# A change to a kernel

A Trainium2 kernel in raw Bass. Each change is traced through the code before it is run; then its result is given, and at the end why.

## The inputs

From the reference program:

~~~python
D_MODEL = 1024
BATCH = 1
SEQ = 256
DEPTH = 2
HEAD_DIM = 64
N_HEADS_TOTAL = D_MODEL // HEAD_DIM
N_SB_HEADS = N_HEADS_TOTAL // 4
DIL_GROUPS = ((128, 1), (512, 4), (2048, 16))
N_DIL_GROUPS = len(DIL_GROUPS)
HEADS_PER_GROUP = (N_HEADS_TOTAL - N_SB_HEADS) // N_DIL_GROUPS
N_DIL_HEADS = HEADS_PER_GROUP * N_DIL_GROUPS
D_DIL = N_DIL_HEADS * HEAD_DIM
D_DIL_OUT = HEADS_PER_GROUP * HEAD_DIM
D_SB = N_SB_HEADS * HEAD_DIM
D_IN = 3 * D_DIL + 3 * D_SB + 2 * D_MODEL
D_FF = 128 * ((8 * D_MODEL // 3 + 127) // 128)
ROPE_THETA = 500000.0
ROPE_DIM = HEAD_DIM // 4
Q_BLOCK = 128
RMS_EPS = 1e-6
ROPE_THETA_2 = 10000.0
NORM_EPS = 1e-6
NEG = -1e30
BRANCH_W = D_MODEL // 2
N_BRANCH = 4
NSA_HEADS = BRANCH_W // HEAD_DIM
NSA_KV = 2
NSA_R = NSA_HEADS // NSA_KV
CMP_LEN = 32
CMP_STRIDE = 16
CMP_HIDDEN = 256
SEL_LEN = 64
SEL_TOPK = 16
NSA_WINDOW = 512
SEL_Q_CHUNK = 32
FORCE_BONUS = 1e3
SWA_HEADS = BRANCH_W // HEAD_DIM
SWA_KV = 2
SWA_R = SWA_HEADS // SWA_KV
def setup_inputs(seed=0):
    out = dict(first_inputs(seed))
    for name, value in second_inputs(seed + 1).items():
        if name != "x":
            out[name + "_2"] = value
    return out
def setup_inputs(seed=0):
    import zlib
    import numpy as np
    out = dict(_drawn_inputs(seed))
    spreads = {}
    factors = {'swa_sinks_2': 5.754, 'conv_b_2': 4.17, 'conv_ln_b_2': 8.0, 'ffn_conv_b_2': 4.95}
    for name, (base, spread) in spreads.items():
        noise = np.random.default_rng([zlib.crc32(name.encode()), seed]).standard_normal(out[name].shape)
        drawn = base * np.exp(spread * noise) if base else spread * noise
        out[name] = jnp.asarray(drawn.astype(out[name].dtype))
    for name, factor in factors.items():
        out[name] = (out[name] * factor).astype(out[name].dtype)
    return out
~~~

## The kernel

This version passes the check below. Parts that the changes do not touch are left out, as marked.

~~~python
import numpy as np
import concourse.bass as bass
from concourse import mybir
from contextlib import ExitStack
F32 = mybir.dt.float32
F32R = mybir.dt.float32r
ALU = mybir.AluOpType
ACT = mybir.ActivationFunctionType
AX = mybir.AxisListType
P = 128
SEQ = 256
TT = SEQ // P
D = 1024
KC = D // P
DH = 64
# ... lines 16 to 18 left out
BIG = 1e30
QSCALE = DH ** -0.5
ARENA = 12656
UNIT = 2048
UC = UNIT // KC
RING = 3
# ... lines 25 to 30 left out
M2_Q, M2_CMP, M2_SLC, M2_WIN, M2_CONV, M2_POOL, M2_DKV, M2_DQ, M2_AG, M2_W1, M2_GATE, M2_OUT, M2_END = (
# ... lines 32 to 38 left out
NSA_H = 8
SWA_JOBS = NSA_H // 2
KVH = 2
GRP = NSA_H // KVH
CMP_LEN, CMP_STRIDE, CMP_HID = 32, 16, 256
NCMP = (SEQ - CMP_LEN) // CMP_STRIDE + 1
CP = 16
# ... lines 46 to 50 left out
CONV_PAD = CONVW - 1
POOL_PAD = 16
POOL_WINDOWS = (2, 4, 8, 16)
NBR = 4
BRC = 4
# ... lines 56 to 59 left out
C_CONVB, C_LNG, C_LNB, C_POOLS, C_POS = 120, 128, 136, 144, 152
# ... lines 61 to 66 left out
JOBS = SWA_JOBS + NSA_H
CMP_AT = 19
POOL_AT = 13
CONV_FROM = 10
LN_AT = 31
BRANCH_ORDER = (2, 3, 1, 0)
FILLS = M2_W1 + NBR * 8
# ... lines 74 to 118 left out
def shape_consts():
    q, k = np.arange(SEQ)[:, None], np.arange(SEQ)[None, :]
    def tiles(ok):
        add = np.where(ok, 0.0, BIG).astype(np.float32)
# ... lines 123 to 144 left out
    return (np.eye(P, dtype=np.float32), np.ascontiguousarray(c1, np.float32), np.ascontiguousarray(c2, np.float32))
def hybrid_network(nc, A, ident_in, c1_in, c2_in, out):
    with ExitStack() as ctx:
# ... lines 148 to 153 left out
        def view(buf, **dims):
            names = " ".join(dims)
            return buf.rearrange(f"p ({names}) -> p {names}", **dims)
        raw = view(sb("raw", RING * UNIT), s=RING, n=UNIT)
        whi = view(sb("whi", RING * UNIT, F32R), s=RING, n=UNIT)
        wlo = view(sb("wlo", RING * UNIT, F32R), s=RING, n=UNIT)
# ... lines 160 to 162 left out
        hhi = view(sb("hhi", KC * SEQ, F32R), c=KC, t=SEQ)
        phase(1)
        hlo = view(sb("hlo", KC * SEQ, F32R), c=KC, t=SEQ)
# ... lines 166 to 182 left out
        ident = sb("ident", P)
# ... lines 184 to 192 left out
        rstd_b = rstd[:, 0:SEQ]
# ... lines 194 to 210 left out
        assert sum(x.shape[1] for x in m1.values()) <= ARENA - len(PAR_TILES) * P
# ... lines 212 to 216 left out
        mn1, den1, rec1 = (view(m1[x], b=2, t=TT) for x in ("mn", "den", "rec"))
# ... lines 218 to 220 left out
        m2 = carve([("mixed", KC * SEQ), ("qa", BRC * SEQ), ("qr", BRC * SEQ), ("dqr", BRC * SEQ), ("kd", 3 * KVH * SEQ),
                    ("vt", 3 * TT * P), ("s", 2 * 2 * 3 * P), ("pt", 2 * 3 * P), ("cpad", BRC * (CONV_PAD + SEQ)),
                    ("w2", 2 * DH), ("sinks", NSA_H), ("ghid", 2 * 2 * KVH * CP), ("kc", 2 * KVH * CP), ("hid", 2 * CMP_HID), ("vb", P),
                    ("sc", TT * P), ("ptc", TT * P), ("ga", TT * 3 * NSA_H), ("mnc", 16), ("denc", 16), ("recc", 16),
# ... lines 225 to 231 stand in the diff
        ln_std, ln_rstd = m2["dqr"][:, 0:SEQ], m2["dqr"][:, SEQ:2 * SEQ]
        gated_tmp = view(m2["dqr"][:, 2 * SEQ:], c=2, t=SEQ)
        kd = view(m2["kd"], k=3, g=KVH, t=SEQ)
        vt = view(m2["vt"], k=3, t=TT, n=P)
        s2 = view(m2["s"], b=2, i=2, n=3 * P)
        ktmp = view(m2["s"][:, 0:3 * SEQ], k=3, t=SEQ)
        cmp_kv = view(m2["s"][:, 3 * SEQ:5 * SEQ], v=2, t=SEQ)
        pt2 = view(m2["pt"], i=2, n=3 * P)
        pool_w = view(m2["pt"][:, 0:4 * P], g=4, n=P)
        cpad = view(m2["cpad"], c=BRC, t=CONV_PAD + SEQ)
        blkf = view(sq.rearrange("p c t -> p (c t)")[:, 0:2 * CJ * 2 * NCMP], v=2, j=CJ, g=KVH, n=NCMP)
        blk_hi, blk_lo = (x.rearrange("p b c t -> p b (c t)")[:, :, 0:CJ * 2 * NCMP] for x in (hidhi, hidlo))
        conv_acc = sq
        w2v = view(m2["w2"], m=2, d=DH)
        w2k = view(m2["ptc"], m=2, copy=2, d=DH)
        neg_sinks = m2["sinks"]
# ... lines 248 to 253 stand in the diff
        ga = view(m2["ga"], t=TT, n=3 * NSA_H)
        mnc, denc, recc = m2["mnc"], m2["denc"], m2["recc"]
        mn2, den2, rec2, dsk, es = (view(m2[x], b=2, t=TT, i=2) for x in ("mn", "den", "rec", "dsk", "es"))
        fix16 = m2["fix"]
        pool_flat = gates.rearrange("p c t -> p (c t)")
        PW = POOL_PAD + SEQ
        pool_u, pool_a, pool_b = (view(pool_flat[:, i * 4 * PW:(i + 1) * 4 * PW], g=4, t=PW) for i in range(3))
# ... lines 261 to 275 left out
        cos2, sin2 = (table(C2_AT, x, SEQ).unsqueeze(1).broadcast_to([P, 2, SEQ]) for x in ("cos", "sin"))
# ... lines 277 to 302 left out
        def bank(b, a=0, n=512):
            return ps[:, b, a:a + n]
# ... lines 305 to 309 left out
        hi_ready = sems("hi_ready", RING)
        lo_ready = sems("lo_ready", RING)
        used = sems("used", RING)
        x_in_0, x_in_1, gain_in, first_in, first_hi, first_lo = (
            sem(n) for n in ("x_in_0", "x_in_1", "gain_in", "first_in", "first_hi", "first_lo"))
        par_in, ident_in_s, c1_in_s, c2_in_s, out_s = (sem(n) for n in ("par_in", "ident_in", "c1_in", "c2_in", "out_s"))
# ... lines 316 to 346 left out
        def gate_unit_at(k, i):
            return M2_GATE + 6 * k + i
        def branch_units(k):
            return gate_unit_at(k, 4), gate_unit_at(k, 5)
        first_of, second_of = ({branch_units(k)[n]: k for k in range(NBR)} for n in range(2))
        def fill_of(i, dp=0):
            if i < M2_W1:
# ... lines 354 to 365 stand in the diff
        job_turned = {score_unit(j) + 3: j for j in range(JOBS)}
        job_done = {score_unit(j) + 4: j for j in range(JOBS)}
        ROPES = [x for x in TURNS if x[1] != "cmp"]
        ROPE_OF_Q = [n for n, x in enumerate(ROPES) if x[1] == "q"]
        ROPE_OF_K = [n for n, x in enumerate(ROPES) if x[1] == "k"]
        def mn_steps(l, j):
            return l * (4 * SWA_JOBS + 2 * NSA_H) + 2 * j + 2 * min(j, SWA_JOBS)
        def p_steps(l, j):
            return l * (4 * JOBS + SWA_JOBS) + 4 * j + min(j, SWA_JOBS)
        def rec_steps(l, j):
            return 2 * (l * JOBS + j)
        def uses1(l, s):
            return l * (L1_UNITS // RING) + s // RING
        def uses2(l, s):
            return DEPTH * (L1_UNITS // RING) + l * (L2_UNITS // RING) + s // RING
        @block.sync
        def _(sp):
            def load(slot, n, uses, src):
                sp.wait_ge(lo_ready[slot], uses)
# ... lines 385 to 425 left out
            for l in range(0, DEPTH):
# ... lines 427 to 432 left out
                for v in range(2):
                    for part in range(2):
                        src = A["nsa_cmp_w1_2"][bass.ds(l, 1), v, part * D:(part + 1) * D, :]
                        load(s % RING, UNIT, uses2(l, s), src.rearrange("a (j p) c -> p (a j) c", p=P))
                        s += 1
                for n in BRANCH_ORDER:
                    for i in range(4):
                        if n:
                            src = cols(A["w_gate_2"], l, n * D + i * UC)
                        else:
                            src = A["w_gate_2"].rearrange("l (k p) c -> (l k) p c", p=P)[bass.ds(l * KC, KC), :, i * UC:(i + 1) * UC] \
# ... lines 444 to 446 left out
                    for i in range(2):
                        w = A["w_branch_2"].rearrange("l n d c -> (l n d) c")
                        src = w[bass.ds(l * (NBR * BRC * P) + (n * BRC * P + i * UC), UC), :]
# ... lines 450 to 459 left out
        def _(pe):
            def mm3(o, w_hi, w_lo, m_hi, m_lo, start, stop):
                pe.matmul(o, w_hi, m_hi, start=start, stop=False, skip_group_check=True)
                pe.matmul(o, w_hi, m_lo, start=False, stop=False, skip_group_check=True)
                return pe.matmul(o, w_lo, m_hi, start=False, stop=stop, skip_group_check=True)
# ... lines 465 to 518 left out
            def project_tokens(slot, c0, n, width, o):
                for t in range(TT):
                    for k in range(KC):
                        c = k * width + c0
                        tok = slice(t * P, (t + 1) * P)
                        pe.matmul(o[:, t, :], hhi[:, k, tok], whi[:, slot, c:c + n], start=(k == 0), stop=False)
                        pe.matmul(o[:, t, :], hlo[:, k, tok], whi[:, slot, c:c + n], start=False, stop=False)
                        last = pe.matmul(o[:, t, :], hhi[:, k, tok], wlo[:, slot, c:c + n], start=False,
                                         stop=(k == KC - 1))
                return last
# ... lines 529 to 575 left out
            def out_proj(uses, s, y_ready, y_before, m=None):
                kc = 0
                for n in OUT_CHUNKS:
# ... lines 579 to 581 left out
                    final = kc + n == KC
# ... lines 583 to 634 left out
            def mixer1(l):
# ... lines 636 to 648 left out
                def scores(hs):
# ... lines 650 to 652 left out
                    for g in range(NG):
                        h = g * G1_HEADS + hs
                        lane = slice((h % 2) * DH, (h % 2) * DH + DH)
# ... lines 656 to 659 left out
                def attend(hs):
# ... lines 661 to 671 left out
                    def times_v(g):
# ... lines 673 to 675 left out
                        lane = slice((hs % 2) * DH, (hs % 2) * DH + DH)
# ... lines 677 to 687 left out
                def sb_scores():
                    pe.wait_ge(s_taken, (l + 1) * 2 * G1_HEADS)
                    for half in range(2):
                        if half:
                            pe.wait_ge(sb_z, l * 2 + 1)
                        lane = slice(half * DH, half * DH + DH)
# ... lines 694 to 706 left out
                def sb_times_v():
                    pe.wait_ge(sb_wm, l * 2 + 2)
                    for i in range(SBH):
                        lane = slice((i % 2) * DH, (i % 2) * DH + DH)
# ... lines 711 to 765 left out
            def mixer2(l):
# ... lines 767 to 769 left out
                def fill(i, dp=0):
                    f = fill_of(i, dp)
                    if f >= 2:
                        pe.wait_ge(taken2, l * FILLS + f - 1)
                    return f % 2
                def turn(n, kind, k):
                    unit = TURNS[n][0]
                    pe.wait_ge(taken2, l * FILLS + unit)
                    pe.wait_ge(rot2_taken, l * len(ROPES) + sum(x[1] != "cmp" for x in TURNS[:n]))
                    if n and TURNS[n - 1][1] == "cmp":
                        pe.wait_ge(blk_ready, (l + 1) * BLK_STEPS)
                    if kind == "q":
                        src = qa[:, 2 * k:2 * k + 2, :] if k < 2 else dqr[:, 2 * k - 4:2 * k - 2, :]
                        last = pe.matmul(bank(4), rot2, src, start=True, stop=True)
                    else:
                        for b, m, src in ((3, dup, ktmp[:, k, :]), (4, rotdup, ktmp[:, k, :])) if kind == "k" else \
                                ((3, dup, cmp_kv[:, 0, :]), (4, dup, cmp_kv[:, 1, :])):
                            for g in range(KVH):
                                last = pe.matmul(bank(b, g * SEQ, SEQ), m[:, g, :], src, start=True, stop=True)
                    last.then_inc(rot2_done, 1)
                def scores(j):
                    if j == 0:
                        pe.wait_ge(rope2_done, (l + 1) * len(ROPES) - 1)
                    else:
# ... lines 794 to 806 stand in the diff
                    if j == 0:
                        pe.wait_ge(pool_lo, (l + 1) * BRC)
                    for i in range(2):
                        src = s2[:, j % 2, i, :]
                        for n in range(3):
                            last = pe.transpose(bank(5 + i, n * P, P), src[:, n * P:(n + 1) * P], ident)
                    last.then_inc(t2_done, 1)
# ... lines 814 to 835 stand in the diff
                    if i == M2_W1:
                        pe.wait_ge(rot2_taken, (l + 1) * len(ROPES))
                        pe.wait_ge(blk_split, (l + 1) * 2)
                    slot = i % RING
                    unit_ready(slot, u(i))
                    o = bank(4, v * CMP_HID, CMP_HID)[0:KVH * NCMP, :]
                    for jl in range(CJ // 2):
                        j = part * (CJ // 2) + jl
# ... lines 844 to 846 left out
                    last.then_inc(used[slot], 1)
# ... lines 848 to 884 left out
                def branch(k):
# ... lines 886 to 895 left out
                    for dp in range(KC // 2):
                        b = fill(ia, dp)
                        for i in range(2):
                            c = 2 * dp + i
                            for kc in range(BRC):
# ... lines 901 to 904 left out
                                if dp == KC // 2 - 1 and i == 1 and kc % 2:
                                    last.then_inc(used[slot], 1)
# ... lines 907 to 912 left out
                for i in range(2, M2_OUT):
# ... lines 914 to 917 left out
                    elif M2_W1 <= i < M2_GATE:
                        compress(i)
                    else:
                        b = fill(i)
# ... lines 922 to 929 stand in the diff
                                turn(0, *TURNS[0][1:])
                            if i in K_UNITS:
                                last = project_tokens(slot, P, P, UC, bank(b, SEQ, SEQ).rearrange("p (t n) -> p t n", t=TT))
                            else:
                                last = project(slot, 1, bank(b, SEQ, SEQ))
                            last.then_inc(used[slot], 1)
# ... lines 936 to 941 stand in the diff
                        scores(job_scored[i])
                    if i == CMP_AT:
                        hidden_turn()
                    if i == CMP_AT + 1:
# ... lines 946 to 950 left out
                    if i == LN_AT:
                        pe.wait_ge(conv_step, (l + 1) * CONVW * BRC)
# ... lines 953 to 966 left out
            pe.wait_ge(c2_in_s, 16)
# ... lines 968 to 979 left out
        def _(act):
# ... lines 981 to 1139 left out
            def gate_unit(l, i):
                act.wait_ge(unit_taken, l * M1_PROJ + i + 1)
                part = gates[:, 2 * (i - M1_GATE):2 * (i - M1_GATE) + 2, :]
# ... lines 1143 to 1202 left out
            def mixer2(l):
# ... lines 1204 to 1206 left out
                def probabilities(j):
                    n = l * JOBS + j
                    b = j % 2
                    act.wait_ge(mn2_step, mn_steps(l, j + 1))
                    for i in range(2):
                        for t, part in ((0, slice(0, P)), (1, slice(P, 3 * P))):
                            x = s2[:, b, i, part]
                            act.activation(x, x, ACT.Exp, bias=mn2[:, b, t, i:i + 1], scale=-1.0,
# ... lines 1215 to 1220 stand in the diff
                def out_hi(j):
                    n = sorted(OUTPUTS).index(j)
                    buf, c = OUTPUTS[j]
                    act.wait_ge(pv2_done, l * JOBS + j + 1)
                    if j >= SWA_JOBS:
                        act.wait_ge(used[branch_units(1)[1] % RING], uses2(l, branch_units(1)[1]) + 1)
                    act.activation(brhi[:, buf, c:c + 2, :], bank(7), ACT.Copy).then_inc(ob2_hi, 1)
                for v, dst in ((0, w2k[:, :, 0, :]), (0, w2k[:, :, 1, :]), (1, w2v)):
                    src = A["nsa_cmp_w2_2"][bass.ds(l, 1), v]
                    act.dma_start(dst, src.rearrange("a (m p) d -> p (a m) d", p=P)).then_inc(small_in, 16)
                act.dma_start(pool_w, A["pool_w_2"][bass.ds(l, 1)].rearrange("a g c d -> c (a g) d")).then_inc(small_in, 16)
                act.dma_start(neg_sinks, A["swa_sinks_2"][bass.ds(l, 1), :].broadcast_to([P, NSA_H])).then_inc(small_in, 16)
                if l == 0:
                    final_norm(lambda: next_split(0))
                else:
# ... lines 1236 to 1241 stand in the diff
                    if i - 1 in job_turned:
                        turned(job_turned[i - 1])
                    if i - 1 in job_done and job_done[i - 1] in OUTPUTS:
                        out_hi(job_done[i - 1])
                    if i in first_of:
                        k = first_of[i]
                        for dp in range(KC // 2):
                            act.wait_ge(taken2, l * FILLS + fill_of(gate_unit_at(k, dp)) + 1)
                            x = gate_buf[:, k % 2, 2 * dp:2 * dp + 2, :]
                            act.activation(x, x, ACT.Tanh, scale=0.5).then_inc(gates_on, 1)
                    if not joint and i:
                        next_split(i)
                    if i == 5:
                        for v in range(2):
                            act.wait_ge(blk_ready, l * BLK_STEPS + (v + 1) * BLK_STEPS // 2)
                            act.activation(blk_hi[:, v, :], blkf[:, v, :, :, :].rearrange("p j g n -> p (j g n)"), ACT.Copy) \
                                .then_inc(blk_hi_done, 1)
                    if i == M2_CONV + 4:
# ... lines 1260 to 1268 stand in the diff
                            act.activation(brhi[:, 0, g, :], bank(5 + g // 2, (g % 2) * SEQ, SEQ), ACT.Copy,
                                           scale=par_col(C_POOLS + BRC * l + g)).then_inc(pool_hi, 1)
                    if i == CMP_AT:
                        act.wait_ge(used[(CMP_AT - 1) % RING], uses2(l, CMP_AT - 1) + 1)
                        act.activation(hid_tok[0:KVH * NCMP, :], bank(4)[0:KVH * NCMP, :], ACT.Gelu_apprx_tanh).then_inc(gelu_done, 1)
                    if i == CMP_AT + 1:
                        act.wait_ge(hid_turned, l + 1)
                        act.activation(ghid.rearrange("p v m g n -> p (v m) g n")[:, :, :, 0:NCMP],
                                       bank(4, 0, P).rearrange("p (x n) -> p x n", x=4)[:, :, 0:KVH * NCMP]
                                       .rearrange("p x (g n) -> p x g n", g=KVH), ACT.Copy).then_inc(gelu_done, 1)
                        act.wait_ge(gelu_done, l * 3 + 2)
                        act.wait_ge(pads, l * 3 + 2)
                        act.activation(hid_rep, ghid[:, 1, :, :, :].rearrange("p m g n -> p m (g n)").unsqueeze(2)
                                       .broadcast_to([P, 2, GRP, KVH * CP]), ACT.Copy).then_inc(gelu_done, 1)
                    if i == CMP_AT + 3:
                        act.wait_ge(sc_step, l * SC_STEPS + 4)
                        act.activation(sc, sc, ACT.Exp, scale=-1.0).then_inc(sc_exp, 1)
# ... lines 1286 to 1290 left out
                    if i == LN_AT + 2:
                        act.wait_ge(ln_var, l + 1)
                        act.activation(ln_std, bank(4, SEQ, SEQ), ACT.Sqrt, scale=2.0, bias=eps_col).then_inc(ln_stdd, 1)
# ... lines 1294 to 1300 left out
                    if joint:
                        if second_of[i] == NBR - 1:
                            for c in range(KC // 2):
                                act.wait_ge(y2_done, l * (KC // 2) + c + 1)
                                act.activation(hhi[:, 2 * c:2 * c + 2, :], mixed2[:, 2 * c:2 * c + 2, :], ACT.Copy,
                                               scale=0.5).then_inc(y2_hi, 1)
# ... lines 1307 to 1322 left out
        def _(pool):
# ... lines 1324 to 1343 left out
            def mixer1(l):
# ... lines 1345 to 1352 left out
                for hs in range(G1_HEADS):
                    n = l * G1_HEADS + hs
                    pool.wait_ge(rec_done, n + 1)
                    for t, part in ((1, s1[:, hs % 2, 0:NG * SEQ]), (0, s1[:, hs % 2, NG * SEQ:])):
                        rec = rec1[:, hs % 2, t:t + 1].broadcast_to([P, part.shape[1]])
                        pool.tensor_tensor(part, part, rec, ALU.mult).then_inc(p_normed, 1)
# ... lines 1359 to 1367 left out
            def zero(dst, done):
                column = zero_col.unsqueeze(2).broadcast_to(dst.shape)
                pool.tensor_tensor(dst, column, column, ALU.add).then_inc(done, 1)
# ... lines 1371 to 1378 left out
                    pool.tensor_tensor(hidf, act_out, conv2[:, 1, :, :].rearrange("p c t -> p (c t)"), ALU.mult) \
                        .then_inc(scaled_done, 1)
            def mixer2(l):
                pool.wait_ge(h_ready, KC * (3 * DEPTH + 1 + 2 * l))
# ... lines 1383 to 1427 stand in the diff
        @block.vector
        def _(dve):
            def split_lo(slot, uses, n=UNIT):
                dve.wait_ge(hi_ready[slot], uses + 1)
                dve.tensor_tensor(wlo[:, slot, 0:n], raw[:, slot, 0:n], whi[:, slot, 0:n].bitcast(F32), ALU.subtract) \
                    .then_inc(lo_ready[slot], 1)
            def h_lo(hn, gain, c):
                dve.wait_ge(h_hi, KC * hn + c + 1)
                dve.scalar_tensor_tensor(hlo[:, c, :], xT[:, c, :], gain[:, c:c + 1], hhi[:, c, :].bitcast(F32),
                                         ALU.mult, ALU.subtract).then_inc(h_ready, 1)
# ... lines 1438 to 1441 left out
            def update(a, done_slot, done_uses, scale, c):
                if c < KC - 2:
                    dve.wait_ge(acc_done, a * (KC // 2 - 1) + c // 2 + 1)
                else:
                    dve.wait_ge(used[done_slot], done_uses + 1)
                dve.scalar_tensor_tensor(xT[:, c, :], bank(4 + c // 2, (c % 2) * SEQ, SEQ), scale, xT[:, c, :],
                                         ALU.mult, ALU.add).then_inc(x_updated, 1)
            def ffn(uses, f, n):
# ... lines 1450 to 1452 left out
                def gate(p, slot, u):
# ... lines 1454 to 1524 left out
            def final_rstd():
                first, second, both = col_rec[:, 0:TT], col_rec[:, TT:2 * TT], rstd[:, SEQ:SEQ + TT]
# ... lines 1527 to 1548 left out
            def mixer1(l):
# ... lines 1550 to 1556 left out
                def take(i):
                    done(i)
                    out2 = bank(i % 2).rearrange("p (c t) -> p c t", c=2)
                    if i < M1_V or M1_SBQ <= i <= M1_SBK:
                        c = 2 * i if i < M1_V else 2 * (i - 3)
                        scale = QSCALE if i < M1_K or i == M1_SBQ else 1.0
# ... lines 1563 to 1594 left out
                def denominators(hs):
                    n = l * G1_HEADS + hs
                    dve.wait_ge(p_done, 2 * n + 2)
                    dve.reciprocal(rec1[:, hs % 2, :], den1[:, hs % 2, :]).then_inc(rec_done, 1)
# ... lines 1599 to 1686 left out
            def ffn_conv(uses, l):
# ... lines 1688 to 1739 left out
                hidden_lo(p, p % 2)
                if l + 1 < DEPTH:
                    split_lo(0, uses(0) + PAIRS)
                    split_lo(1, uses(0) + PAIRS)
            def mixer2(l):
# ... lines 1745 to 1752 stand in the diff
                    dve.wait_ge(used[i % RING], uses2(l, i) + 1)
                def take(i):
                    done(i)
                    f = fill_of(i)
                    src = two(bank(f % 2))
                    if i in K_UNITS:
                        k = K_UNITS[i]
                        dve.tensor_tensor(ktmp[:, k, :], bank(f % 2, 0, SEQ), rstd_b, ALU.mult)
                        dve.tensor_tensor(vt[:, k, :, :], bank(f % 2, SEQ, SEQ).rearrange("p (t n) -> p t n", t=TT),
# ... lines 1762 to 1769 stand in the diff
                        dst, scale = qa[:, 2 * i:2 * i + 2, :], QSCALE
                    elif i == M2_CMP:
                        dst = cmp_kv
                    elif M2_DQ <= i < M2_AG:
                        c = 2 * (i - M2_DQ)
                        dst, scale = dqr[:, c:c + 2, :], QSCALE
                    elif M2_POOL <= i < M2_DKV:
                        c = 2 * (i - M2_POOL)
                        dst = pool_u[:, c:c + 2, POOL_PAD:]
                    elif i < M2_CONV + 2:
                        c = 2 * (i - M2_CONV)
                        dst = conv_a[:, c:c + 2, :]
                    elif i < M2_POOL:
                        c = 2 * (i - M2_CONV - 2)
                        if i == M2_CONV + 2:
                            dve.wait_ge(pads, (l + 1) * 3)
                        dst = cpad[:, c:c + 2, CONV_PAD:]
                    else:
                        k, j = divmod(i - M2_GATE, 6)
                        dst = gate_buf[:, k % 2, 2 * j:2 * j + 2, :]
                    if scale is None:
                        dve.tensor_tensor(dst, src, rstd_over(2), ALU.mult).then_inc(taken2, 1)
                    else:
                        dve.scalar_tensor_tensor(dst, src, scale, rstd_over(2), ALU.mult, ALU.mult).then_inc(taken2, 1)
                def turn(n, kind, k):
                    dve.wait_ge(rot2_done, l * len(TURNS) + n + 1)
                    if kind == "q":
# ... lines 1797 to 1806 stand in the diff
                        dve.tensor_tensor(kd[:, k, :, :], two(bank(3)), cos2, ALU.mult)
                        dve.tensor_tensor(ropes2, two(bank(4)), sin2, ALU.mult).then_inc(rot2_taken, 1)
                        dve.wait_ge(rot2_taken, r + 1)
                        dve.tensor_tensor(kd[:, k, :, :], kd[:, k, :, :], ropes2, ALU.add).then_inc(rope2_done, 1)
                    else:
                        for v in range(2):
                            pos = par[:, bass.ds(C_POS + (l * 2 + v) * CJ, CJ)]
                            for half in range(2):
                                lane = slice(half * DH, half * DH + DH)
                                tok = bank(3 + v)[lane, :].rearrange("p (g n j h) -> p h j g n", g=KVH, j=CJ // 2, h=2)
                                for jj in range(2):
                                    js = slice(jj * CJ // 2, (jj + 1) * CJ // 2)
                                    dve.tensor_tensor(blkf[lane, v, js, :, :], tok[:, half, :, :, jj:jj + NCMP],
                                                      pos[lane, js].unsqueeze(2).unsqueeze(3).broadcast_to([DH, CJ // 2, KVH, NCMP]),
                                                      ALU.add).then_inc(blk_ready, 1)
                def blk_low():
                    for v in range(2):
                        dve.wait_ge(blk_hi_done, l * 2 + v + 1)
                        dve.tensor_tensor(blk_lo[:, v, :], blkf[:, v, :, :, :].rearrange("p j g n -> p (j g n)"),
                                          blk_hi[:, v, :].bitcast(F32), ALU.subtract).then_inc(blk_split, 1)
                def softmax(j):
# ... lines 1828 to 1832 left out
                    dve.scalar_tensor_tensor(s2[:, b, :, :], ps[:, 2:4, 0:3 * P], -1.0, window if j < SWA_JOBS else causal,
                                             ALU.mult, ALU.add).then_inc(s2_taken, 1)
                    dve.wait_ge(s2_taken, n + 1)
                    m = mn_steps(l, j)
                    dve.tensor_reduce(mn2[:, b, 0, :], s2[:, b, :, 0:P], AX.X, ALU.min).then_inc(mn2_step, 1)
                    dve.tensor_reduce(mn2[:, b, 1, :], s2[:, b, :, P:], AX.X, ALU.min).then_inc(mn2_step, 1)
                    if j < SWA_JOBS:
# ... lines 1840 to 1844 left out
                        dve.tensor_tensor(dsk[:, b, :, :], mn2[:, b, :, :], sinks, ALU.subtract).then_inc(mn2_step, 1)
                def denominators(j):
                    n = l * JOBS + j
                    b = j % 2
                    r = rec_steps(l, j)
                    if j < SWA_JOBS:
                        dve.wait_ge(p2_done, p_steps(l, j + 1))
                        dve.tensor_tensor(den2[:, b, :, :], den2[:, b, :, :], es[:, b, :, :], ALU.add).then_inc(rec2_done, 1)
# ... lines 1853 to 1863 stand in the diff
                    dve.wait_ge(sc_scored, l + 1)
                    base = l * SC_STEPS
                    for t in range(TT):
                        dve.scalar_tensor_tensor(sc[:, t, :, :], bank(4, SEQ + t * P, P).rearrange("p (h n) -> p h n", n=CP), -1.0,
                                                 cmpadd[:, t, :].unsqueeze(1).broadcast_to([P, NSA_H, CP]), ALU.mult, ALU.add) \
# ... lines 1869 to 1874 left out
                def compressed_norm():
# ... lines 1876 to 1878 left out
                    dve.wait_ge(ga_on, l + 1)
                    dve.tensor_reduce(denc, flat, AX.X, ALU.add).then_inc(sc_den, 1)
# ... lines 1881 to 1883 left out
                    rec = recc.rearrange("p (t r g) -> p t r g", t=TT, r=GRP)
                    for t in range(TT):
                        dve.tensor_tensor(rec[:, t, :, :], rec[:, t, :, :], ga[:, t, 0:NSA_H].rearrange("p (g r) -> p r g", r=GRP),
                                          ALU.mult).then_inc(sc_den, 1)
                    dve.wait_ge(sc_den, base + 4)
                    dve.tensor_tensor(flat, flat, recc.unsqueeze(2).broadcast_to([P, TT * NSA_H, CP]), ALU.mult).then_inc(sc_den, 1)
                    dve.wait_ge(sc_den, base + 5)
# ... lines 1891 to 1896 stand in the diff
                        src = (pool_a, pool_b)[g % 2][:, g, :]
                        n = l * 12 + 3 * g
                        u = pool_u[:, g, :]
                        if g:
                            dve.wait_ge(pooled, n)
                        dve.tensor_tensor(fix16, src[:, POOL_PAD:2 * POOL_PAD], inv_count[:, g, :], ALU.mult).then_inc(pooled, 1)
                        dve.scalar_tensor_tensor(u[:, 2 * POOL_PAD:], src[:, 2 * POOL_PAD:], 1.0 / w, u[:, 2 * POOL_PAD:], ALU.mult,
                                                 ALU.subtract).then_inc(pooled, 1)
# ... lines 1905 to 1907 left out
                def conv_taps(a, b):
                    for n in range(a, b):
# ... lines 1910 to 1915 left out
                        else:
                            dve.wait_ge(conv_step, l * CONVW * BRC + n - BRC + 1)
                            dve.scalar_tensor_tensor(conv_acc[:, c, :], x, w, conv_acc[:, c, :], ALU.mult, ALU.add) \
                                .then_inc(conv_step, 1)
                def branch(k):
# ... lines 1921 to 1926 left out
                    for dp in range(KC // 2):
# ... lines 1928 to 1933 left out
                        dst = mixed2[:, c, :] if k == 0 else gated_tmp
# ... lines 1935 to 1956 left out
                for i in range(M2_OUT):
# ... lines 1958 to 1966 left out
                    if i == CMP_AT + 2:
                        dve.wait_ge(kcvb_done, l + 1)
                        for g in range(KVH):
                            dve.tensor_tensor(kc_two[:, g, :, :], bank(4, g * CP, CP).unsqueeze(1).broadcast_to([P, 2, CP]),
                                              on_half.unsqueeze(2).broadcast_to([P, 2, CP]), ALU.mult).then_inc(kcvb_taken, 1)
# ... lines 1972 to 1977 stand in the diff
                        blk_low()
                    if i == M2_CONV:
                        dve.wait_ge(small_in, (l + 1) * 16 * N_SMALL)
                        dve.tensor_scalar(neg_sinks, neg_sinks, -1.0, None, ALU.mult).then_inc(sinks_negated, 1)
                    if i - 1 in job_scored:
                        softmax(job_scored[i - 1])
                    if i == CMP_AT + 3:
                        compressed_softmax()
                    if i == POOL_AT + 1:
                        dve.wait_ge(pool_hi, (l + 1) * 4)
                        for g in range(4):
                            dve.scalar_tensor_tensor(brlo[:, 0, g, :], bank(5 + g // 2, (g % 2) * SEQ, SEQ),
                                                     par_col(C_POOLS + BRC * l + g), brhi[:, 0, g, :].bitcast(F32), ALU.mult,
                                                     ALU.subtract).then_inc(pool_lo, 1)
                    if i == CONV_FROM:
                        dve.wait_ge(cg_on, l + 1)
                        dve.tensor_tensor(cpad[:, :, CONV_PAD:], cpad[:, :, CONV_PAD:], conv_a, ALU.mult).then_inc(c_ready, 1)
                        dve.wait_ge(c_ready, l + 1)
                    if joint:
                        branch(second_of[i])
                        next_split(i)
                        if i - 2 in job_scored:
                            denominators(job_scored[i - 2])
                    if i == CMP_AT + 5:
                        compressed_norm()
                    if i in conv_cut and not opens:
                        conv_taps(conv_at, conv_cut[i])
                        conv_at = conv_cut[i]
                    if i - 1 in job_scored and not opens:
                        denominators(job_scored[i - 1])
                    if i == LN_AT + 1:
                        dve.wait_ge(ln_mean, l + 1)
                        dve.scalar_tensor_tensor(conv_acc, bank(4, 0, SEQ).unsqueeze(1).broadcast_to([P, BRC, SEQ]), -2.0, conv_acc,
                                                 ALU.mult, ALU.add).then_inc(ln_cent, 1)
# ... lines 2012 to 2061 left out
~~~

## The check

Each version is built for the chip and then run in the instruction-level simulator with its race detector on. The run must end, and the outputs must be finite and agree with the reference within bounds. A version can fail by a data race, a semaphore race, a deadlock, NaN or inf, wrong values, a read of memory that it has not written, or a refusal by the build. The simulator fills memory that was never written with NaN and refuses most reads of bytes that still belong to an earlier tile. The race detector takes semaphore waits and drains, with what follows from them, as order. Queue order serves between TensorE's matmuls and transposes, except in the row-tile case below; on another engine it does not order a compute instruction's write after an earlier compute instruction's read, whatever the distance. It also counts as data races, when nothing orders them, two engines on one PSUM bank and 32-partition quadrant, reads included; two matmuls from different row tiles of one tiling mode into one bank and quadrant; and two Pool instructions in which different Q7 cores both read or both write the same 16 partitions, the cores being counted from each operand's start partition. A wait on an engine's compute instruction covers its earlier compute instructions. Most reads of SBUF or PSUM bytes last written under another tensor's name are refused, padding included.

## Change 1, to the kernel above

~~~diff
--- before.py
+++ after.py
@@ -225,7 +225,6 @@
                     ("mn", 8), ("den", 8), ("rec", 8), ("dsk", 8), ("es", 8), ("fix", POOL_PAD)])
         mixed2 = view(m2["mixed"], c=KC, t=SEQ)
         conv_a = view(m2["mixed"][:, 0:BRC * SEQ], c=BRC, t=SEQ)
-        ropec2 = view(m2["mixed"][:, BRC * SEQ:BRC * SEQ + 2 * SEQ], c=2, t=SEQ)
         ropes2 = view(m2["mixed"][:, BRC * SEQ + 2 * SEQ:], c=2, t=SEQ)
         qa, qr, dqr = (view(m2[x], c=BRC, t=SEQ) for x in ("qa", "qr", "dqr"))
         ln_sq = silu_out = qa
@@ -248,6 +247,7 @@
         ghid = view(m2["ghid"], v=2, m=2, g=KVH, n=CP)
         kc_two = view(m2["kc"], g=KVH, h=2, n=CP)
         hid_tok = m2["hid"]
+        ga_rows = m2["hid"][:, 0:SEQ]
         vb, ptc = m2["vb"], m2["ptc"]
         sc = view(m2["sc"], t=TT, h=NSA_H, n=CP)
         hid_rep = view(m2["sc"], m=2, r=GRP, x=KVH * CP)
@@ -354,12 +354,12 @@
                 return i
             k, j = divmod(i - M2_GATE, 6)
             return M2_W1 + 8 * k + (j if j < 4 else 4 + dp)
-        def by_pool(i):
-            return i % RING == 0 and RING < i < M2_END and i != M2_GATE - 1 or i % RING == 1 and M2_GATE < i <= LN_AT + 3
         TURNS = ((1, "q", 0), (2, "q", 1), (3, "cmp", 0), (4, "k", 0), (5, "k", 1), (12, "k", 2), (13, "q", 2), (14, "q", 3))
         K_UNITS = {M2_SLC: 0, M2_WIN: 1, M2_DKV: 2}
         OUTPUTS = {1: (1, 0), 3: (1, 2), SWA_JOBS + 3: (1, 0), SWA_JOBS + 7: (1, 2)}
         N_OUT = len(OUTPUTS)
+        def job_of(j):
+            return (j, 2) if j < SWA_JOBS else ((j - SWA_JOBS) // 2, (j - SWA_JOBS) % 2)
         def score_unit(j):
             return JOB_AT + 2 * j
         job_scored = {score_unit(j): j for j in range(JOBS)}
@@ -794,13 +794,13 @@
                         if j == SWA_JOBS // 2:
                             pe.wait_ge(rope2_done, (l + 1) * len(ROPES))
                         pe.wait_ge(s2_taken, l * JOBS + j)
-                    for i in range(2):
-                        h = 2 * j + i if j < SWA_JOBS else j - SWA_JOBS
-                        lane = slice((h % 2) * DH, (h % 2) * DH + DH)
-                        q = (dqr if j < SWA_JOBS else qr)[lane, h // 2, :]
-                        k = kd[lane, 2 if j < SWA_JOBS else i, h // GRP, :]
-                        pe.matmul(bank(2 + i, 0, P), q[:, 0:P], k[:, 0:P], start=True, stop=True)
-                        last = pe.matmul(bank(2 + i, P, SEQ), q[:, P:], k, start=True, stop=True)
+                    c, kind = job_of(j)
+                    for t, keys in ((1, SEQ), (0, P)):
+                        for i in range(2):
+                            lane = slice(i * DH, i * DH + DH)
+                            q = (dqr if j < SWA_JOBS else qr)[lane, c, t * P:(t + 1) * P]
+                            k = kd[lane, kind, 2 * c // GRP, 0:keys]
+                            last = pe.matmul(bank(2 + i, t * P, keys), q, k, start=True, stop=True)
                     last.then_inc(s2_done, 1)
                 def turn_job(j):
                     pe.wait_ge(p2_normed, (l * JOBS + j + 1) * 4)
@@ -814,22 +814,24 @@
                 def times_v(j):
                     done = sum(x < j for x in OUTPUTS)
                     pe.wait_ge(ob2_ready, l * N_OUT + done)
+                    if j == 0:
+                        pe.wait_ge(ga_on, l + 1)
                     pe.wait_ge(pt2_taken, l * JOBS + j + 1)
                     if j >= SWA_JOBS:
                         pe.wait_ge(ptc_taken, l + 1)
+                    c, kind = job_of(j)
+                    lane = slice(2 * c // GRP * DH, (2 * c // GRP + 1) * DH)
+                    o = [bank(7, (c % 2) * SEQ, SEQ)[i * DH:(i + 1) * DH, :] for i in range(2)]
+                    first, final = j < SWA_JOBS, j < SWA_JOBS or kind == 1
+                    if j >= SWA_JOBS and kind == 0:
+                        for i in range(2):
+                            r = (2 * c + i) % GRP
+                            row = slice(r * KVH * CP, (r + 1) * KVH * CP)
+                            pe.matmul(o[i], vb[row, lane], ptc[row, :], start=True, stop=False)
                     for i in range(2):
-                        h = 2 * j + i if j < SWA_JOBS else j - SWA_JOBS
-                        g, r = h // GRP, h % GRP
-                        o = bank(7, (h // 2 % 2) * SEQ, SEQ)[(h % 2) * DH:(h % 2) * DH + DH, :]
-                        kind = 2 if j < SWA_JOBS else i
-                        lane = slice(g * DH, (g + 1) * DH)
-                        first, final = (True, True) if j < SWA_JOBS else (False, i == 1)
-                        if j >= SWA_JOBS and i == 0:
-                            row = slice(r * KVH * CP, (r + 1) * KVH * CP)
-                            pe.matmul(o, vb[row, lane], ptc[row, :], start=True, stop=False)
-                            pe.wait_ge(pt2_taken, l * JOBS + j + 1)
-                        pe.matmul(o, vt[:, kind, 0, lane], pt2[:, i, 0:SEQ], start=first, stop=False)
-                        last = pe.matmul(o[:, P:], vt[:, kind, 1, lane], pt2[:, i, SEQ:], start=False, stop=final)
+                        pe.matmul(o[i], vt[:, kind, 0, lane], pt2[:, i, 0:SEQ], start=first, stop=False)
+                    for i in range(2):
+                        last = pe.matmul(o[i][:, P:], vt[:, kind, 1, lane], pt2[:, i, SEQ:], start=False, stop=final)
                     last.then_inc(pv2_done, 1)
                 def compress(i):
                     v, part = divmod(i - M2_W1, 2)
@@ -922,8 +924,11 @@
                         slot = i % RING
                         unit_ready(slot, u(i))
                         if i == M2_AG:
-                            project_tokens(slot, 0, 24, 24, bank(b, 0, TT * 24).rearrange("p (t n) -> p t n", t=TT)) \
-                                .then_inc(used[slot], 1)
+                            for k in range(KC):
+                                w = slice(k * 3 * NSA_H, (k + 1) * 3 * NSA_H)
+                                last = mm3(bank(b, 0, SEQ)[0:3 * NSA_H, :], whi[:, slot, w], wlo[:, slot, w], hhi[:, k, :],
+                                           hlo[:, k, :], k == 0, k == KC - 1)
+                            last.then_inc(used[slot], 1)
                         else:
                             project(slot, 0, bank(b, 0, SEQ))
                             if i == 2:
@@ -936,6 +941,12 @@
                     for n, (unit, kind, k) in enumerate(TURNS):
                         if unit == i:
                             turn(n, kind, k)
+                    if i == M2_AG + 2:
+                        pe.wait_ge(taken2, l * FILLS + M2_AG + 1)
+                        for t in range(TT):
+                            last = pe.transpose(bank(7, t * 3 * NSA_H, 3 * NSA_H), ga_rows[0:3 * NSA_H, t * P:(t + 1) * P],
+                                                ident[0:3 * NSA_H, 0:3 * NSA_H])
+                        last.then_inc(ga_raw, 1)
                     if i == POOL_AT:
                         pool_mix()
                     if i in job_scored:
@@ -1215,6 +1226,12 @@
                                            accum_out=den2[:, b, t, i:i + 1]).then_inc(p2_done, 1)
                     if j < SWA_JOBS:
                         act.activation(es[:, b, :, :], dsk[:, b, :, :], ACT.Exp).then_inc(p2_done, 1)
+                def normalize(j):
+                    act.wait_ge(rec2_done, rec_steps(l, j + 1))
+                    for i in range(2):
+                        for t, part in ((0, slice(0, P)), (1, slice(P, 3 * P))):
+                            x = s2[:, j % 2, i, part]
+                            act.activation(x, x, ACT.Copy, scale=rec2[:, j % 2, t, i:i + 1]).then_inc(p2_normed, 1)
                 def turned(j):
                     act.wait_ge(t2_done, l * JOBS + j + 1)
                     act.activation(pt2, ps[:, 5:7, 0:3 * P], ACT.Copy).then_inc(pt2_taken, 1)
@@ -1236,6 +1253,8 @@
                     pre_norm(1, 3 * DEPTH + 3, C_MIXPRE + KC * l, lambda: next_split(0))
                 for i in range(M2_OUT):
                     joint = i in second_of
+                    if i - 2 in job_scored:
+                        normalize(job_scored[i - 2])
                     if i == CMP_AT + 7:
                         act.wait_ge(sc_pt, l + 1)
                         act.activation(ptc, bank(4, 0, TT * P), ACT.Copy).then_inc(ptc_taken, 1)
@@ -1260,9 +1279,9 @@
                         act.wait_ge(taken2, l * FILLS + M2_CONV + 4)
                         x = cpad[:, :, CONV_PAD:]
                         act.activation(x, x, ACT.Sigmoid).then_inc(cg_on, 1)
-                    if i == M2_AG + 1:
-                        act.wait_ge(taken2, l * FILLS + M2_AG + 1)
-                        act.activation(ga, ga, ACT.Sigmoid).then_inc(ga_on, 1)
+                    if i == M2_AG + 3:
+                        act.wait_ge(ga_raw, l + 1)
+                        act.activation(ga, bank(7, 0, TT * 3 * NSA_H).rearrange("p (t n) -> p t n", t=TT), ACT.Sigmoid).then_inc(ga_on, 1)
                     if i == POOL_AT + 1:
                         act.wait_ge(pool_mm, l + 1)
                         for g in range(4):
@@ -1383,45 +1402,6 @@
                 zero(pool_u[:, :, 0:POOL_PAD], pads)
                 zero(ghid.rearrange("p v m g n -> p (v m g) n")[:, :, NCMP:], pads)
                 zero(cpad[:, :, 0:CONV_PAD], pads)
-                def cosines(n, k):
-                    unit = TURNS[n][0]
-                    pool.wait_ge(taken2, l * FILLS + unit)
-                    if k >= 1:
-                        pool.wait_ge(rope2_done, l * len(ROPES) + ROPE_OF_Q[k - 1] + 1)
-                    src = qa[:, 2 * k:2 * k + 2, :] if k < 2 else dqr[:, 2 * k - 4:2 * k - 2, :]
-                    pool.tensor_tensor(ropec2, src, cos2, ALU.mult).then_inc(cos2_done, 1)
-                def split_lo(i):
-                    slot = i % RING
-                    pool.wait_ge(hi_ready[slot], uses2(l, i) + 1)
-                    pool.tensor_tensor(wlo[:, slot, :], raw[:, slot, :], whi[:, slot, :].bitcast(F32), ALU.subtract) \
-                        .then_inc(lo_ready[slot], 1)
-                def window_sums():
-                    pool.wait_ge(taken2, l * FILLS + M2_POOL + 2)
-                    pool.wait_ge(pads, (l + 1) * 3)
-                    for n, (dst, src, g, w) in enumerate(((pool_a, pool_u, 0, 1), (pool_b, pool_a, 1, 2), (pool_a, pool_b, 2, 4),
-                                                          (pool_b, pool_a, 3, 8))):
-                        if n:
-                            pool.wait_ge(pool_step, l * 4 + n)
-                        a = 2 * w - 1
-                        pool.tensor_tensor(dst[:, g:, a:], src[:, g:, a:], src[:, g:, a - w:PW - w], ALU.add).then_inc(pool_step, 1)
-                def normalize(j):
-                    pool.wait_ge(rec2_done, rec_steps(l, j + 1))
-                    for i in range(2):
-                        for t, part in ((0, slice(0, P)), (1, slice(P, 3 * P))):
-                            x = s2[:, j % 2, i, part]
-                            rec = rec2[:, j % 2, t, i:i + 1].broadcast_to(x.shape)
-                            pool.tensor_tensor(x, x, rec, ALU.mult).then_inc(p2_normed, 1)
-                for i in range(M2_END - 2):
-                    for n, (unit, kind, k) in enumerate(TURNS):
-                        if kind == "q" and unit == i:
-                            cosines(n, k)
-                    if i == M2_POOL + 2:
-                        window_sums()
-                    if i - 2 in job_scored:
-                        normalize(job_scored[i - 2])
-                    if by_pool(i + 2):
-                        split_lo(i + 2)
-            pool.wait_ge(c2_in_s, 16)
             for l in range(0, DEPTH):
                 mixer2(l)
                 ffn_conv(l)
@@ -1745,8 +1725,6 @@
                 two = lambda x: x.rearrange("p (c t) -> p c t", c=2)
                 rstd_t = rstd[:, SEQ:SEQ + TT]
                 def next_split(i):
-                    if by_pool(i + 2):
-                        return
                     n = {M2_AG: KC * 24, M2_OUT: D, M2_OUT + 1: D}.get(i + 2, UNIT)
                     split_lo((i + 2) % RING, uses2(l, i + 2), n)
                 def done(i):
@@ -1762,8 +1740,8 @@
                                           rstd_t.unsqueeze(2).broadcast_to([P, TT, P]), ALU.mult).then_inc(taken2, 1)
                         return
                     if i == M2_AG:
-                        dve.tensor_tensor(ga, bank(f % 2, 0, TT * 24).rearrange("p (t n) -> p t n", t=TT),
-                                          rstd_t.unsqueeze(2).broadcast_to([P, TT, 24]), ALU.mult).then_inc(taken2, 1)
+                        n = 3 * NSA_H
+                        dve.tensor_tensor(ga_rows[0:n, :], bank(f % 2, 0, SEQ)[0:n, :], rstd_b[0:n, :], ALU.mult).then_inc(taken2, 1)
                         return
                     scale = None
                     if i < M2_CMP:
@@ -1797,10 +1775,13 @@
                         r = l * len(ROPES) + ROPE_OF_Q[k]
                         dve.wait_ge(rope2_done, r)
                         dve.tensor_tensor(ropes2, two(bank(4)), sin2, ALU.mult).then_inc(rot2_taken, 1)
+                        src = qa[:, 2 * k:2 * k + 2, :] if k < 2 else dqr[:, 2 * k - 4:2 * k - 2, :]
+                        dst = qr[:, 2 * k:2 * k + 2, :] if k < 2 else dqr[:, 2 * k - 4:2 * k - 2, :]
+                        dve.wait_ge(taken2, l * FILLS + TURNS[n][0])
+                        dve.tensor_tensor(dst, src, cos2, ALU.mult).then_inc(cos2_done, 1)
                         dve.wait_ge(rot2_taken, r + 1)
                         dve.wait_ge(cos2_done, l * 4 + k + 1)
-                        dst = qr[:, 2 * k:2 * k + 2, :] if k < 2 else dqr[:, 2 * k - 4:2 * k - 2, :]
-                        dve.tensor_tensor(dst, ropec2, ropes2, ALU.add).then_inc(rope2_done, 1)
+                        dve.tensor_tensor(dst, dst, ropes2, ALU.add).then_inc(rope2_done, 1)
                     elif kind == "k":
                         r = l * len(ROPES) + ROPE_OF_K[k]
                         dve.wait_ge(rope2_done, r)
@@ -1853,11 +1834,11 @@
                         dve.wait_ge(rec2_done, r + 1)
                         dve.reciprocal(rec2[:, b, :, :], den2[:, b, :, :]).then_inc(rec2_done, 1)
                     else:
-                        h = j - SWA_JOBS
+                        c, kind = job_of(j)
                         dve.wait_ge(p2_done, p_steps(l, j + 1))
                         dve.reciprocal(rec2[:, b, :, :], den2[:, b, :, :]).then_inc(rec2_done, 1)
                         dve.wait_ge(rec2_done, r + 1)
-                        gate = ga.rearrange("p t (b h) -> p t b h", b=3)[:, :, 1:3, h]
+                        gate = ga.rearrange("p t (b h) -> p t b h", b=3)[:, :, 1 + kind, 2 * c:2 * c + 2]
                         dve.tensor_tensor(rec2[:, b, :, :], rec2[:, b, :, :], gate, ALU.mult).then_inc(rec2_done, 1)
                 def compressed_softmax():
                     flat = sc.rearrange("p t h n -> p (t h) n")
@@ -1891,6 +1872,15 @@
                     for t in range(TT):
                         dve.tensor_tensor(sc[:, t, :, :], sc[:, t, :, :], cmp01[:, t, :].unsqueeze(1).broadcast_to([P, NSA_H, CP]),
                                           ALU.mult).then_inc(sc_den, 1)
+                def window_sums():
+                    dve.wait_ge(taken2, l * FILLS + M2_POOL + 2)
+                    dve.wait_ge(pads, (l + 1) * 3)
+                    for n, (dst, src, g, w) in enumerate(((pool_a, pool_u, 0, 1), (pool_b, pool_a, 1, 2), (pool_a, pool_b, 2, 4),
+                                                          (pool_b, pool_a, 3, 8))):
+                        if n:
+                            dve.wait_ge(pool_step, l * 4 + n)
+                        a = 2 * w - 1
+                        dve.tensor_tensor(dst[:, g:, a:], src[:, g:, a:], src[:, g:, a - w:PW - w], ALU.add).then_inc(pool_step, 1)
                 def pool_means():
                     dve.wait_ge(pool_step, (l + 1) * 4)
                     for g, w in enumerate(POOL_WINDOWS):
@@ -1972,6 +1962,8 @@
                         dve.tensor_tensor(vb, bank(4, P, P), blockdiag, ALU.mult).then_inc(kcvb_taken, 1)
                     if i == 0:
                         final_rstd() if l == 0 else pre_rstd(1)
+                    if i == POOL_AT - 1:
+                        window_sums()
                     if i == POOL_AT:
                         pool_means()
                     if i == 5:
~~~

### Trace

1. Hunks in order.
- `ropec2` is dropped from `mixed`. `ga_rows` becomes columns 0:256 of `hid`.
- `by_pool` is removed and `job_of` added: NSA jobs become (head pair c, kind) instead of one head with two kinds.
- `scores` changes its operands in banks 2/3. `times_v` changes its order in bank 7 and gains a `ga_on` wait.
- The M2_AG projection turns to a [24, 256] output. Two transposes into bank 7 add `ga_raw`, and ACT reads bank 7 into `ga`.
- `normalize` moves from Pool to ACT. Cosines, window sums and all `split_lo` calls move from Pool to DVE.
- `denominators` takes a gate per kind and head pair.

2. Unit numbers. `TURNS` waits on `taken2` with the unit before each turn. This gives Q 0-1, CMP 2, SLC 3, WIN 4, CONV 5-8, POOL 9-10, DKV 11, DQ 12-13, AG 14, W1 15-18, GATE 19. `CMP_AT = 19` waiting on unit 18 agrees. `branch_units(k)` is then (23,24), (29,30), (35,36), (41,42), and M2_OUT is 43.

3. Scores. Job 4 gives c=0, kind 0; job 5 gives c=0, kind 1; job 11 gives c=3, kind 1. With `lane = i*DH`, i=0 uses rows 0-63 into bank 2 and i=1 uses rows 64-127 into bank 3. Do two row tiles meet in one bank? Within a job they do not, since the bank follows i. Across jobs each bank keeps its row tile. Group 2c//4 is 0,0,1,1, which is right for heads 2c and 2c+1.

4. `times_v`. For job 4, the `vb` matmuls use rows 0:32 into partitions 0-63 and rows 32:64 into partitions 64-127 of bank 7. These row tiles differ, but so do the quadrants. Does the second `start=True` clear the first group's bits? The Trainium skill's PSUM page limits the clear to the quadrants written, so `o[0]` keeps its bits. Job 5 accumulates with `first=False`. Job 6 starts c=1 in columns 256:512 and clears bits of a half already finished. Outputs at jobs 7 and 11 still hold two head pairs each.

5. Gates. `mm3` writes bank(b)[0:24, 0:256]. DVE scales it by `rstd_b[0:24]` into `ga_rows`. PE at unit 16 waits for `taken2` of 15 fills, the same count `fill(16)` already needs. The transposes are [24,128] to [128,24], with a matching identity. `hid_tok` is rewritten by ACT at i=19 after the `used` wait for unit 18, which covers the earlier transposes.

6. Bank 7. ACT reads it at i=17 after `ga_raw`, and `times_v(0)` has `pe.wait_ge(ga_on, l + 1)` before it writes. Denominators read `ga` after a `p2_done` wait on ACT, which covers the earlier sigmoid. No race appears.

7. Rotary on DVE. `rot2_done` protects `dqr` against PE's read before the in-place cosine product. `ropes2` is guarded by `rope2_done`, and the sum waits for `cos2_done` at l*4+k+1, with four increments a layer. The counts close. `window_sums` at i=12 needs own fills up to 11, Pool's `pads`, and its own `pool_step` chain; `pool_means` follows at 13. That closes too.

8. `normalize` on ACT, operands. Copy with a [P,1] scale is legal. It makes four `p2_normed` increments, matching `(l * JOBS + j + 1) * 4`. `rec2` for job j+2 is rewritten only after `p2_done` of j+2, which is behind `normalize(j)` on ACT.

9. `normalize` on ACT, progress. It stands at the top of ACT's iteration s+2 for a job scored at s, and needs `rec2_done` from DVE's `denominators(j)`. Normally DVE issues that at s+1. At that point DVE has needed hi halves at most through unit s+3, which ACT's `next_split(s+1)` provides before s+2. No cycle there.

10. The deferred case. DVE runs `denominators(job_scored[i - 1])` only when `not opens`; in a joint iteration it runs `branch(second_of[i])`, then `next_split(i)`, then `denominators(job_scored[i - 2])`. Take i=24 with a job scored at 22. DVE's `next_split(24)` is now `split_lo` of unit 26 and waits `hi_ready[2]` for unit 26. ACT produces that half in iteration 24 or later: `if not joint and i: next_split(i)` skips joint units, and slot 2 stays held by unit 23 until the branch consumes it. ACT's iteration 24 begins with `normalize(4)`, waiting for `rec2_done`, which DVE gives only after that split. ACT waits for DVE and DVE waits for ACT. With Pool holding `normalize`, ACT could go on.

11. Does a job fall at 22? `JOB_AT` is left out. The joint units are 24, 30, 36, 42, so the `i - 2` branch acts only if `JOB_AT` is even. The last output must be ready for branch 42: `out_hi(11)` is at ACT's JOB_AT+27, so JOB_AT is at most 15 if it stays in the loop. The value 14 makes the deferral useful, puts job 0 just after q2's rotation at 13 (`len(ROPES) - 1`), and puts `times_v(0)` at 18 right behind `ga_on` at 17. The value 15 would leave the deferral dead. Even is more probable, but no printed line proves it.

12. Removed Pool splits. `lo_ready` is still incremented once per unit, now always by DVE, and the loads wait on the same counts. Pool's later waits are in left-out lines and are not judged.

13. Weighing. Layout, banks and counts close. The open fault is the wait cycle at unit 24 between ACT's `normalize(4)` and DVE's split of unit 26. It would hold on every schedule if the job grid is even. A hang is forecast; if the grid is odd, a pass is likely, with the bank 7 gate read closed by the `ga_on` wait.

Verdict before the run: it deadlocks (chance of passing: 42 in 100).

### Result

The version deadlocked.

~~~text
DeadlockException: Deadlock detected!
simulate(): machine quiescent with 30 timeline(s) still parked — deadlock:
  core 0 I-11799: parked on SemWait { wait: SyncWait { sync_type: semaphore, id: 217, ant_name: Some("m2_pt2_taken"), wait_mode: sem_ge_imm, wait_value: Some(4), wait_reg: None }, receive_overhead_ns: 29 }
  core 0 I-20661: parked on SemWait { wait: SyncWait { sync_type: semaphore, id: 214, ant_name: Some("m2_rec2_done"), wait_mode: sem_ge_imm, wait_value: Some(10), wait_reg: None }, receive_overhead_ns: 8 }
[cut]
~~~

## Trying a fix

Step 10 found it. `m2_rec2_done` at 10 is `rec_steps(0, 5)`, ACT's `normalize(4)`; `m2_pt2_taken` at 4 is PE's `times_v(3)`, fed by `turned(3)` behind it. The list is cut. ACT must normalize deferred jobs after the joint iteration; moving DVE's denominators would disturb its split order.

~~~diff
--- before.py
+++ after.py
@@ -1254,6 +1254,8 @@
                 for i in range(M2_OUT):
                     joint = i in second_of
-                    if i - 2 in job_scored:
+                    if i - 2 in job_scored and not joint:
                         normalize(job_scored[i - 2])
+                    if i - 1 in second_of and i - 3 in job_scored:
+                        normalize(job_scored[i - 3])
                     if i == CMP_AT + 7:
                         act.wait_ge(sc_pt, l + 1)
~~~

ACT can now issue `turned(3)` and the joint iteration's hi split before it waits. Jobs 4, 7 and 10 are then normalized at 25, 31 and 37, before `turned` needs their transposes at 26, 32 and 38. Every job still gives four `p2_normed`, in order. The risk is that the joint `next_split` on ACT is likely in left-out lines of the same iteration, and that the deadlock hid a later race or wrong value. Chance of passing: 77 in 100.

The patched version passed the check.

The patched version passed, so the check found no second fault behind the deadlock; a chip did not run it. The patch is a cure: `normalize` stays on ACT and only its place after joint units 24, 30 and 36 moves. Jobs 7 and 10 were not tested alone. "would disturb its split order" and "must" are false: `denominators(job_scored[i - 2])` put ahead of `branch` keeps the splits' order and is another possible place to mend. `JOB_AT` of 14 and ACT's joint `next_split` were guesses at left-out lines.

## Why change 1 failed

The rule comes from the code and the message: waits stand in each engine's program order, so a wait may not stand ahead of work that its own producer needs, directly or through another engine, before it can signal. Before the change Pool ran `normalize`, so ACT could go on to `turned(3)` and its later splits while DVE was still in the branch. The Trainium skill's page on hangs calls unsatisfiable semaphore waits a usual cause, so a chip would hang too (not run).

The trace in hindsight. The forecast was right, and step 10 decided it. One side remark is false and one misleads, without effect on the forecast. Step 5 says that `fill(16)` needs the same count, but unit 16 lies in `M2_W1 <= i < M2_GATE` and goes to `compress(i)`; the printed `taken2` wait stands on its own. Step 10's "now" suggests that the split of unit 26 had moved to DVE, but 26 % RING is 2, so `by_pool(26)` was false and DVE made that split before the change too; what moved is `normalize`.

Step 10 holds DVE at `hi_ready` for unit 26 and does not name PE, which is parked at `times_v(3)` waiting for `turned(3)`, behind `normalize(4)` on ACT. Which DVE wait is met first is not printed.

Step 11 rested on the left-out `JOB_AT`. The result supports 14, since JOB_AT+10 then equals joint unit 24 and job 4 is scored at 22. Step 8 leaned on the left-out place of the probabilities call, and step 10 on when unit 23 frees slot 2.

To carry over. When work moves to an engine that also feeds, directly or through another engine, the producer it waits for, walk the program order of every engine in that chain, also through the irregular iterations, here the joint ones where `denominators` is deferred behind `branch` and `next_split`, and look for a wait cycle.
